# Moving the Winograd weight sums of both MLP layers from VectorE adds to accumulating DMAs issued from GpSimd

A Trainium2 kernel in raw Bass, reviewed for correctness before it was run.

## The reference

~~~python
import jax, jax.numpy as jnp
from jax import lax
import numpy as np
D_MODEL = 1024
BATCH = 1
SEQ = 512
DEPTH = 2
CHUNK = 64
N_MIXERS = 2
FOX_HEADS = 16
FOX_HEAD_DIM = D_MODEL // FOX_HEADS
FOX_Q_BLOCK = 128
FOX_IN = 3 * D_MODEL + FOX_HEADS
GLA_HEADS = 4
GLA_KEY_DIM = D_MODEL // 2
GLA_VAL_DIM = D_MODEL
GLA_DK = GLA_KEY_DIM // GLA_HEADS
GLA_DV = GLA_VAL_DIM // GLA_HEADS
GLA_GATE_RANK = 16
GLA_GATE_TAU = 16.0
GLA_IN = 2 * GLA_KEY_DIM + GLA_VAL_DIM + GLA_GATE_RANK + GLA_VAL_DIM
D_FF = 4 * D_MODEL
EPS = 1e-6
N_FOX_LAYERS = (DEPTH + 1) // 2
N_GLA_LAYERS = DEPTH // 2
kernel_name = 'fox_gla_hybrid_trunk'
def rms_norm(x, g):
    xf = x.astype(jnp.float32)
    y = xf * lax.rsqrt(jnp.mean(xf * xf, axis=-1, keepdims=True) + EPS)
    return (y * g.astype(jnp.float32)).astype(x.dtype)
def fox_mixer(h, w_in, b_f, w_out):
    B, S, _ = h.shape
    H, HD, QB = FOX_HEADS, FOX_HEAD_DIM, FOX_Q_BLOCK
    proj = h @ w_in
    q, k, v, f_logit = jnp.split(proj, [D_MODEL, 2 * D_MODEL, 3 * D_MODEL], axis=-1)
    q = q.reshape(B, S, H, HD)
    k = k.reshape(B, S, H, HD)
    v = v.reshape(B, S, H, HD)
    log_f = jax.nn.log_sigmoid((f_logit + b_f).astype(jnp.float32))
    c = jnp.cumsum(log_f, axis=1).transpose(0, 2, 1)
    nqb = S // QB
    q_blocks = q.reshape(B, nqb, QB, H, HD).transpose(1, 0, 3, 2, 4)
    cq_blocks = c.reshape(B, H, nqb, QB).transpose(2, 0, 1, 3)
    t_blocks = jnp.arange(S).reshape(nqb, QB)
    k_pos = jnp.arange(S)
    scale = HD ** -0.5
    def block(args):
        qb, cqb, tb = args
        logits = jnp.einsum('bhqd,bshd->bhqs', qb, k).astype(jnp.float32) * scale
        logits = logits + cqb[..., :, None] - c[:, :, None, :]
        mask = k_pos[None, :] <= tb[:, None]
        logits = jnp.where(mask, logits, -jnp.inf)
        p = jax.nn.softmax(logits, axis=-1)
        return jnp.einsum('bhqs,bshd->bqhd', p.astype(v.dtype), v)
    o = lax.map(block, (q_blocks, cq_blocks, t_blocks))
    o = o.transpose(1, 0, 2, 3, 4).reshape(B, S, D_MODEL)
    return o @ w_out
def gla_mixer(h, w_in, w_gate_up, b_gate, g_norm, w_out):
    B, S, _ = h.shape
    H, DK, DV, C = GLA_HEADS, GLA_DK, GLA_DV, CHUNK
    n = S // C
    proj = h @ w_in
    splits = [GLA_KEY_DIM, 2 * GLA_KEY_DIM, 2 * GLA_KEY_DIM + GLA_VAL_DIM,
              2 * GLA_KEY_DIM + GLA_VAL_DIM + GLA_GATE_RANK]
    q, k, v, z_lr, r = jnp.split(proj, splits, axis=-1)
    g = jax.nn.log_sigmoid((z_lr @ w_gate_up + b_gate).astype(jnp.float32)) / GLA_GATE_TAU
    def to_chunks(t, d):
        return t.astype(jnp.float32).reshape(B, n, C, H, d).transpose(1, 0, 3, 2, 4)
    qc = to_chunks(q, DK) * (DK ** -0.5)
    kc = to_chunks(k, DK)
    vc = to_chunks(v, DV)
    bc = jnp.cumsum(to_chunks(g, DK), axis=3)
    causal = jnp.tril(jnp.ones((C, C), dtype=bool))
    def step(state, inp):
        qj, kj, vj, bj = inp
        diff = bj[:, :, :, None, :] - bj[:, :, None, :, :]
        decay = jnp.exp(jnp.where(causal[:, :, None], diff, -jnp.inf))
        attn = jnp.einsum('bhtk,bhsk,bhtsk->bhts', qj, kj, decay)
        o = jnp.einsum('bhts,bhsv->bhtv', attn, vj) + \
            jnp.einsum('bhtk,bhkv->bhtv', qj * jnp.exp(bj), state)
        b_last = bj[:, :, -1, :]
        k_dec = kj * jnp.exp(b_last[:, :, None, :] - bj)
        state = state * jnp.exp(b_last)[..., None] + jnp.einsum('bhsk,bhsv->bhkv', k_dec, vj)
        return state, o
    state0 = jnp.zeros((B, H, DK, DV), jnp.float32)
    _, o = lax.scan(step, state0, (qc, kc, vc, bc))
    o = o.transpose(1, 0, 3, 2, 4).reshape(B, S, H, DV)
    o = o * lax.rsqrt(jnp.mean(o * o, axis=-1, keepdims=True) + EPS) * g_norm.astype(jnp.float32)
    o = o * jax.nn.silu(r.astype(jnp.float32)).reshape(B, S, H, DV)
    return o.reshape(B, S, D_MODEL).astype(h.dtype) @ w_out
def sqrelu_mlp(h, w_up, w_down):
    return jnp.square(jax.nn.relu(h @ w_up)) @ w_down
def setup_inputs(seed: int = 0) -> dict:
    key = jax.random.key(seed)
    ks = jax.random.split(key, 14)
    D = D_MODEL
    nrm = jax.random.normal
    x = nrm(ks[0], (BATCH, SEQ, D), jnp.float32)
    fox_w_in = nrm(ks[1], (N_FOX_LAYERS, D, FOX_IN), jnp.float32) * D ** -0.5
    fox_b_f = jax.random.uniform(ks[2], (N_FOX_LAYERS, FOX_HEADS), jnp.float32, 0.0, 3.0)
    fox_w_out = nrm(ks[3], (N_FOX_LAYERS, D, D), jnp.float32) * D ** -0.5
    gla_w_in = nrm(ks[4], (N_GLA_LAYERS, D, GLA_IN), jnp.float32) * D ** -0.5
    gla_w_gate_up = nrm(ks[5], (N_GLA_LAYERS, GLA_GATE_RANK, GLA_KEY_DIM), jnp.float32) * GLA_GATE_RANK ** -0.5
    gla_b_gate = 0.1 * nrm(ks[6], (N_GLA_LAYERS, GLA_KEY_DIM), jnp.float32)
    gla_norm_g = 1.0 + 0.05 * nrm(ks[7], (N_GLA_LAYERS, GLA_DV), jnp.float32)
    gla_w_out = nrm(ks[8], (N_GLA_LAYERS, GLA_VAL_DIM, D), jnp.float32) * GLA_VAL_DIM ** -0.5
    mlp_w_up = nrm(ks[9], (DEPTH, D, D_FF), jnp.float32) * D ** -0.5
    mlp_w_down = nrm(ks[10], (DEPTH, D_FF, D), jnp.float32) * D_FF ** -0.5
    norm_mix_g = 1.0 + 0.05 * nrm(ks[11], (DEPTH, D), jnp.float32)
    norm_mlp_g = 1.0 + 0.05 * nrm(ks[12], (DEPTH, D), jnp.float32)
    norm_final_g = 1.0 + 0.05 * nrm(ks[13], (D,), jnp.float32)
    return {'x': x, 'fox_w_in': fox_w_in, 'fox_b_f': fox_b_f, 'fox_w_out': fox_w_out,
            'gla_w_in': gla_w_in, 'gla_w_gate_up': gla_w_gate_up, 'gla_b_gate': gla_b_gate,
            'gla_norm_g': gla_norm_g, 'gla_w_out': gla_w_out,
            'mlp_w_up': mlp_w_up, 'mlp_w_down': mlp_w_down,
            'norm_mix_g': norm_mix_g, 'norm_mlp_g': norm_mlp_g, 'norm_final_g': norm_final_g}
def reference(x, fox_w_in, fox_b_f, fox_w_out, gla_w_in, gla_w_gate_up, gla_b_gate,
              gla_norm_g, gla_w_out, mlp_w_up, mlp_w_down, norm_mix_g, norm_mlp_g,
              norm_final_g):
    h = x
    for i in range(DEPTH):
        j = i // N_MIXERS
        hn = rms_norm(h, norm_mix_g[i])
        if i % N_MIXERS == 0:
            h = h + fox_mixer(hn, fox_w_in[j], fox_b_f[j], fox_w_out[j])
        else:
            h = h + gla_mixer(hn, gla_w_in[j], gla_w_gate_up[j], gla_b_gate[j],
                              gla_norm_g[j], gla_w_out[j])
        h = h + sqrelu_mlp(rms_norm(h, norm_mlp_g[i]), mlp_w_up[i], mlp_w_down[i])
    return rms_norm(h, norm_final_g)
_drawn_inputs = setup_inputs
def setup_inputs(seed=0):
    import zlib
    import numpy as np
    out = dict(_drawn_inputs(seed))
    spreads = {}
    factors = {'gla_b_gate': 2.983, 'gla_norm_g': 3.142}
    for name, (base, spread) in spreads.items():
        noise = np.random.default_rng([zlib.crc32(name.encode()), seed]).standard_normal(out[name].shape)
        drawn = base * np.exp(spread * noise) if base else spread * noise
        out[name] = __import__('jax').numpy.asarray(drawn.astype(out[name].dtype))
    for name, factor in factors.items():
        out[name] = (out[name] * factor).astype(out[name].dtype)
    return out
~~~

## The kernel before

This version passed the check below.

Parts that the change does not touch are left out, as marked.

~~~python
from contextlib import ExitStack
import concourse.bass as bass
from concourse import mybir
F32 = mybir.dt.float32
F32R = mybir.dt.float32r
BF16 = mybir.dt.bfloat16
I32 = mybir.dt.int32
U8 = mybir.dt.uint8
ALU = mybir.AluOpType
ACT = mybir.ActivationFunctionType
AX_X = mybir.AxisListType.X
ds = bass.ds
P = 128
S = 512
TB = S // P
D = 1024
KT = D // P
EPS = 1e-6
LO_ROW, GATE_ROWS, ONES_ROW = 32, 48, 64
DFF = 4 * D
FOX_H = 16
FOX_HD = D // FOX_H
PAIRS = FOX_H // 2
GLA_H = 4
GLA_K = D // 2
DK = GLA_K // GLA_H
DV = D // GLA_H
RANK = 16
TAU = 16.0
ROOT_D = 32.0
ROOT_DV = 16.0
assert ROOT_D ** 2 == D and ROOT_DV ** 2 == DV
LEVELS = 7
MASKED = 1e30
TRI = P * TB * (TB + 1) // 2
OFF = [P * t * (t + 1) // 2 for t in range(TB)]
SCORES = ((3, 2, 0), (2, 3, 0), (1, 4, 0), (0, 4, 2 * P))
PIECES = (tuple((t, 0, t * P) for t in range(4)),
          tuple((t, 1, (t - 1) * P) for t in range(1, 4)) + ((3, 3, 3 * P),),
          tuple((t, 2, (t - 2) * P) for t in range(2, 4)))
WIDTH = (512, 512, 256)
LEVEL_BANK = (0, 1)
QK_BANK = (0, 6)
GAIN = (0, 2, 1, 3)
SLOTS = 4
UNIT = 2048
V_U = ((0, 1), (3, 4))
QK_U = (2, 5, 6, 7, 8, 9, 10, 11)
V_BANKS = ((0, 1, 2, 3), (5, 6, 7, 1))
FOX_OUT_U = 12
MLP0_U = FOX_OUT_U + 4
GROUPS = DFF // D
WINO = GROUPS - 1
WINO_UNITS = 11
U0, U1, U2, U3, W11, T1, T2, W22, T3, W21, T4 = range(WINO_UNITS)
HI_SLOT = (0, 1, 3, 1, 2, 0, 1, 2, 0, 1, 2)
STAGE = (0, 1, 2, 0, 3, 3, 3, 0, 1, 2, 3)
LEFT_FOR = (W21 - WINO_UNITS, T4 - WINO_UNITS, U0, U2, T4 - WINO_UNITS, U1, W11, T1, T2, W22, T3)
WINO_LOADS = ((U0, 0, T3 - WINO_UNITS), (U1, 1, T3 - WINO_UNITS), (U2, 2, T4 - WINO_UNITS),
              (W11, 3, T4 - WINO_UNITS), (U3, 0, U0), (T3, 1, U1), (W21, 2, U2), (W22, 0, U3))
LOADS_PER_SLOT = (3, 2, 2, 1)
A_R1, A_S2, A_S3, A_S4, A_12, A_22, A_11, A_21 = range(8)
PRODUCTS = ((W11, A_11, 4), (T1, A_R1, 6), (T2, A_S2, 4), (W22, A_S4, 6), (T3, A_S3, 4), (W21, A_12, 2), (T4, A_22, 4))
SUMS = ((0, 0, 1), (2, 1, 1), (0, 1, -1), (0, 1, 1), (2, 1, -1), (0, 0, 1), (2, 0, 1))
HB = 2 * P
CLASSIC0_U = MLP0_U + WINO * WINO_UNITS
GLA_U = CLASSIC0_U + 8
GLA_OUT_U = GLA_U + 3 * GLA_H
MLP1_U = GLA_OUT_U + 4
CLASSIC1_U = MLP1_U + WINO * WINO_UNITS
UNITS = CLASSIC1_U + 8
GQK_U = (GLA_U, GLA_U + 4, GLA_U + 6, GLA_U + 9)
GV_U = ((GLA_U + 1, GLA_U + 2), (GLA_U + 7, GLA_U + 8))
GR_U = (GLA_U + 3, GLA_U + 5, GLA_U + 10, GLA_U + 11)
OUT_EARLY = 6
FOX_SLOT = (0, 1, 2, 3, 0, 1, 0, 1, 2, 0, 1, 2, 0, 1, 2, 3)
HEIR_OF = {4: 0, 5: 1, 6: 4, 7: 5, 8: 2, 9: 6, 10: 7, 11: 8, 12: 9, 13: 10, 14: 11, 15: 3}
LEFT_BY = {4: 1, 5: 2, 6: 5, 7: 6, 8: 5, 9: 7, 10: 8, 11: 9, 12: 10, 13: 11, 14: 12, 15: 4,
           GLA_U + 5: GLA_U + 3, GLA_U + 11: GLA_U + 9}
HALVES_OF = {1: ((7, 0),), 2: ((7, 1),), 3: ((8, 0),), 4: ((8, 1),), 5: ((9, 0),), 6: ((9, 1),), 7: ((10, 0),),
             8: ((10, 1),), 9: ((11, 0),), 10: ((11, 1),), 11: ((12, 0), (12, 1)), 12: ((13, 0), (13, 1)),
             14: ((14, 0), (14, 1))}
LOADS_AFTER = {0: (6, 8), 2: (7,), 4: (9,), 6: (10,), 8: (11,), 10: (12,), 12: (13,), 14: (14,)}
MOVES = 7
HALVED = (0, 7, 8, 9, 10, 11, 12, 13, 14)
# ... lines 86 to 105 left out
def loaded(c, slot):
    wino = (c >= CLASSIC0_U) + (c >= CLASSIC1_U)
    return sum(loads_of(u) for u in range(c + 1) if plain(u) and slot_of(u) == slot) + wino * WINO * LOADS_PER_SLOT[slot]
def wino_loaded(layer, unit):
    loads = [(u, slot) for u, slot, _ in WINO_LOADS]
    slot = dict(loads)[unit]
    of_slot = [u for u, at in loads if at == slot]
    return loaded((MLP0_U, MLP1_U)[layer] - 1, slot) + of_slot.index(unit) + 1, LOADS_PER_SLOT[slot], slot
FOX_ADDS = 0
MLP0_ADDS = FOX_ADDS + 8
WINO_ADDS = 2 * len(PRODUCTS)
MLP_ADDS = WINO_ADDS * WINO + 8
GLA_ADDS = MLP0_ADDS + MLP_ADDS
MLP1_ADDS = GLA_ADDS + 8
ADDS = MLP1_ADDS + MLP_ADDS
U_PARTS = 5
U_LAYER = U_PARTS * WINO + 8
class Steps:
    def __init__(self, eng, sem):
        self.eng, self.sem, self.n, self.turns = eng, sem, 0, 0
    def enter(self, turn, per):
        self.turns, self.per, self.at = turn * per, per, self.n
    def leave(self, turns):
# ... lines 129 to 134 left out
def fox_gla_trunk(nc, x, fox_w_in, fox_b_f, fox_w_out, gla_w_in, gla_w_gate_up, gla_b_gate,
# ... lines 136 to 146 left out
    with ExitStack() as ctx:
        def sb(name, shape, dt=F32, at=ctx):
            return at.enter_context(nc.sbuf_tensor(name, shape, dt))
        def sem(name):
            return ctx.enter_context(nc.semaphore(name))
# ... lines 152 to 221 left out
        bank = [ctx.enter_context(nc.psum_tensor(f"bank{i}", [P, S], F32)) for i in range(8)]
# ... lines 223 to 226 left out
        out_stored, fgain_scaled = sem("out_stored"), sem("fgain_scaled")
        w_loaded = [sem(f"w_loaded{s}") for s in range(SLOTS)]
        w_hi_half, w_lo_half = sem("w_hi_half"), sem("w_lo_half")
        w_hi_made, w_lo_made, w_begun = sem("w_hi_made"), sem("w_lo_made"), sem("w_begun")
        gate_hi_made, gate_lo_made, f_summed = sem("gate_hi_made"), sem("gate_lo_made"), sem("f_summed")
        pool_step, ident_made, fox_consts_made, warmed = (
            sem("pool_step"), sem("ident_made"), sem("fox_consts_made"), sem("warmed"))
        gla_filled, xor_filled, xor_made, xor_cut, masks_made = (
            sem("gla_filled"), sem("xor_filled"), sem("xor_made"), sem("xor_cut"), sem("masks_made"))
        levels_zeroed = sem("levels_zeroed")
        dve_step, act_step = sem("dve_step"), sem("act_step")
        squared, hn_made, hn_turned, hT_hi_made, hT_lo_made = (
            sem("squared"), sem("hn_made"), sem("hn_turned"), sem("hT_hi_made"), sem("hT_lo_made"))
        rstd_made, left_scaled, y_left, y_right = (
            sem("rstd_made"), sem("left_scaled"), sem("y_left"), sem("y_right"))
        mlp_scale_made, h_turned = sem("mlp_scale_made"), sem("h_turned")
        added, sum_done = sem("added"), sem("sum_done")
        t_made, s_made = sem("t_made"), sem("s_made")
        up_done, relu_made, u_made, u_hi_made, u_lo_made = (
            sem("up_done"), sem("relu_made"), sem("u_made"), sem("u_hi_made"), sem("u_lo_made"))
        f_done, f_abs, f_ln, c_made = sem("f_done"), sem("f_abs"), sem("f_ln"), sem("c_made")
        v_done, v_hi_made, v_lo_made = sem("v_done"), sem("v_hi_made"), sem("v_lo_made")
        qk_done, qk_hi_made, qk_lo_made, qk_moved = (
            sem("qk_done"), sem("qk_hi_made"), sem("qk_lo_made"), sem("qk_moved"))
        scores_done, least_made, exp_made, rinv_made = (
            sem("scores_done"), sem("least_made"), sem("exp_made"), sem("rinv_made"))
        probs_act, probs_dve = sem("probs_act"), sem("probs_dve")
        probs_turned, pT_hi_made, pT_lo_made = sem("probs_turned"), sem("pT_hi_made"), sem("pT_lo_made")
        o_done, o_hi_made, o_lo_made = sem("o_done"), sem("o_hi_made"), sem("o_lo_made")
        z_done, z_scaled = sem("z_done"), sem("z_scaled")
        only_made, wide_done, wide_copied, grstd_made = (
            sem("only_made"), sem("wide_done"), sem("wide_copied"), sem("grstd_made"))
        gq_done, gk_done, gq_copied, gk_copied = (
# ... lines 260 to 276 left out
        def flat(ap):
            return ap.rearrange("p c n -> p (c n)")
        probs, pT_hi, pT_lo = w_stage[:, 3, 0:TRI], w_hi[:, 3, 0:TRI], w_lo[:, 3, 0:TRI]
        vo_by_head = vo[:].rearrange("p i (j f d) -> p i j f d", j=TB, f=4)
        def v_part(half, j, lo):
# ... lines 282 to 312 left out
        def _(sp):
            def load(i, per, c, dst, src):
                if c < MLP0_U:
                    if c in HEIR_OF:
                        sp.wait_ge(w_lo_made, HEIR_OF[c] + 1)
                else:
                    late = {CLASSIC0_U: 1, CLASSIC0_U + 2: 1, CLASSIC1_U: 1, CLASSIC1_U + 2: 1}.get(c, 0)
                    sp.wait_ge(w_lo_made, c - SLOTS + 1 + late)
                sp.dma_start(dst, src).then_inc(w_loaded[slot_of(c)], 16)
            def rows_of(src, row, first, slot):
                return (w_stage[:, slot, :].rearrange("p (k n) -> p k n", k=KT // 2),
                        src[:, ds(row, KT // 2), first:first + S])
            def load_rows(i, per, c, src, row):
                for j in range(4):
                    load(i, per, c + j, *rows_of(src, row + (j % 2) * (KT // 2), (j // 2) * S, slot_of(c + j)))
            def load_fox(c):
# ... lines 329 to 333 left out
                elif c in QK_U:
                    pair = QK_U.index(c)
                    to = w_stage[:, slot_of(c), :].rearrange("p (k a two d) -> p k a two d", k=KT, a=2, two=2)
                    if c in HEIR_OF:
                        sp.wait_ge(w_lo_made, HEIR_OF[c] + 1)
                    for two in range(2):
                        for a in range(2):
                            first = two * D + (pair * 2 + a) * FOX_HD
                            dma = sp.dma_start(to[:, :, a, two, :], fox_in_d[:, :, first:first + FOX_HD])
                            dma.then_inc(w_loaded[slot_of(c)], 16)
                else:
                    half = 0 if c in V_U[0] else 1
# ... lines 346 to 363 left out
            def load_mlp(layer, c):
                with sp.Fori(0, WINO) as g:
                    for unit, slot, free in WINO_LOADS:
                        sp.wait_ge(w_lo_made, g * WINO_UNITS + (c + free + 1))
                        if unit < 4:
                            dma = sp.dma_start(cols(w_stage, slot, 256), up_d[layer][:, :, ds(g * D + unit * 256, 256)])
                        else:
                            two, half = {W11: (0, 0), T3: (0, 1), W21: (1, 0), W22: (1, 1)}[unit]
                            dma = sp.dma_start(w_stage[:, slot, :].rearrange("p (k n) -> p k n", k=KT // 2),
                                               down_pairs_d[layer][:, ds(g * (KT // 2), KT // 2), two,
                                                                   half * S:(half + 1) * S])
                        dma.then_inc(w_loaded[slot], 16)
                c += WINO * WINO_UNITS
                for j in range(4):
# ... lines 378 to 390 left out
            for c in range(GLA_U, GLA_OUT_U):
                if c in GQK_U:
                    a, to = GQK_U.index(c), cols(w_stage, slot_of(c), 2 * DK)
                    load(0, 0, c, to[:, :, 0:DK], gla_in_d[:, :, a * DK:(a + 1) * DK])
                    sp.dma_start(to[:, :, DK:2 * DK], gla_in_d[:, :, GLA_K + a * DK:GLA_K + (a + 1) * DK]).then_inc(
                        w_loaded[slot_of(c)], 16)
                elif c in GR_U:
                    first = 2 * GLA_K + D + RANK + GR_U.index(c) * DV
                    load(0, 0, c, cols(w_stage, slot_of(c), DV), gla_in_d[:, :, first:first + DV])
                else:
                    pair = 0 if c in GV_U[0] else 1
                    load(0, 0, c, *rows_of(gla_in_d, GV_U[pair].index(c) * (KT // 2), 2 * GLA_K + pair * S, slot_of(c)))
            load_rows(0, 0, GLA_OUT_U, gla_out_d, 0)
            load_mlp(1, MLP1_U)
            for t in range(TB - 1):
                sp.wait_ge(y_left, t + 1)
# ... lines 407 to 412 left out
        def _(pool):
            mine = Steps(pool, pool_step)
            step = mine.then
            def select(ap, op, value, base, pattern, mult=1):
                return pool.affine_select(out=ap, in_=ap, compare_op=op, fill=value, base=base,
                                          pattern=pattern, channel_multiplier=mult)
            def rsqrt(to, squares, more, columns):
                to = to[:, columns]
                step(pool.tensor_tensor(to, squares[:, columns], more[:, columns], ALU.add))
                return pool.tensor_tensor(to, to, minus_half[:, columns], ALU.pow)
            def mlp_norm(layer, n):
                pool.wait_ge(squared, n * 2 * TB + TB)
                step(pool.tensor_tensor(ss[:, 0, :], ss[:, 0, :], ss[:, 1, :], ALU.add))
                step(pool.tensor_tensor(ss[:, 0, :], ss[:, 0, :], mean_eps[:], ALU.add))
                step(pool.tensor_tensor(mlp_scale[:], ss[:, 0, :], minus_one[:], ALU.pow))
                pool.tensor_tensor(mlp_minus[:], mlp_scale[:], minus_one[:], ALU.mult).then_inc(mlp_scale_made, 1)
            def gla_norm():
                pool.wait_ge(squared, 5 * TB)
                step(pool.tensor_tensor(ss[:, 0, :], ss[:, 0, :], ss[:, 1, :], ALU.add))
                step(pool.tensor_tensor(ss[:, 0, :], ss[:, 0, :], mean_eps[:], ALU.add))
                step(pool.tensor_tensor(rstd[:], ss[:, 0, :], minus_half[:], ALU.pow))
                pool.tensor_tensor(only[:], ident[:].unsqueeze(1).to_broadcast([P, TB, P]),
                                   rstd[:].unsqueeze(2).to_broadcast([P, TB, P]), ALU.mult).then_inc(only_made, 1)
                pool.tensor_tensor(half_rstd, rstd[:], one_half[:], ALU.mult).then_inc(grstd_made, 1)
            def norm(n):
                if n:
                    pool.wait_ge(squared, n * 2 * TB)
                    step(pool.tensor_tensor(ss[:, 0, :], ss[:, 0, :], sum_eps[:], ALU.add))
                for t in range(TB):
                    pool.wait_ge(squared, n * 2 * TB + t + 1)
                    rsqrt(rstd, ss[:, 1, :], ss[:, 0, :] if n else sum_eps, slice(t, t + 1)).then_inc(rstd_made, 1)
            step(pool.memset(ident[:], 0.0))
# ... lines 445 to 449 left out
            select(ident[:], ALU.not_equal, 1.0, 0, [[-1, P]]).then_inc(ident_made, 1)
            norm(0)
            step(pool.memset(ident16[:], 0.0))
            select(ident16[:], ALU.not_equal, 1.0, 0, [[-1, P]]).then_inc(fox_consts_made, 1)
            step(pool.memset(causal16[:], 0.0))
            select(causal16[:], ALU.is_ge, MASKED, 0, [[0, 2], [-1, P]]).then_inc(fox_consts_made, 1)
            step(pool.memset(qk_scale[:], 1.0))
            pool.memset(qk_scale[0:FOX_HD, :], -FOX_HD ** -0.5).then_inc(fox_consts_made, 1)
            pool.memset(fp(qb[FOX_HD:FOX_HD + 2, :, :]), 1.0).then_inc(fox_consts_made, 1)
            mlp_norm(0, 1)
            pool.wait_ge(gate_lo_made, 1)
            pool.iota(xor, pattern=[[0, P]], base=0, channel_multiplier=1).then_inc(xor_filled, 1)
            pool.iota(other, pattern=[[1, P]], base=0, channel_multiplier=0).then_inc(xor_filled, 1)
            pool.wait_ge(xor_made, 1)
            select(xor, ALU.is_gt, 0.0, 0, [[1, P]], -1).then_inc(xor_cut, 1)
            pool.wait_ge(h_turned, 2 * KT)
            pool.memset(gup[:], 0.0).then_inc(gla_filled, 1)
            pool.memset(root[:], 1.0).then_inc(gla_filled, 1)
            pool.memset(zT[:], 1.0).then_inc(gla_filled, 1)
            gla_norm()
            step(pool.memset(restart[:], 1.0))
            pool.memset(restart[:, :, 0:1], 0.0).then_inc(gla_filled, 1)
            pool.memset(ql[:], 0.0).then_inc(levels_zeroed, 1)
            pool.memset(kl[:], 0.0).then_inc(levels_zeroed, 1)
            for a in range(GLA_H):
                pool.wait_ge(tail_exp, a + 1)
                pool.wait_ge(gk_copied, a + 1)
                pool.tensor_tensor(tail[:], tail[:], by_block(gk[:])[:, 0:TB - 1, :], ALU.mult).then_inc(ktail_made, 1)
                pool.wait_ge(through_made, a + 1)
                pool.wait_ge(gq_copied, a + 1)
                pool.tensor_tensor(flat(since[:]), flat(since[:]), gq[:], ALU.mult).then_inc(qsince_made, 1)
                for j in range(2):
                    two = slice(2 * j, 2 * j + 2)
                    pool.wait_ge(go_squared, a * TB + (2 * j + 2))
                    step(rsqrt(orstd, oss, mean_eps, two))
                    pool.tensor_tensor(orstd[:, two], orstd[:, two], half_rstd[:, two], ALU.mult).then_inc(orstd_made, 1)
            mlp_norm(1, 3)
            norm(4)
        @block.scalar
        def _(act):
            mine = Steps(act, act_step)
            for t in range(1, TB, 2):
                act.dma_start(h[:, t, :], x_d[t]).then_inc(x_loaded[t], 16)
            for j, g in enumerate((norm_mix_g, norm_mlp_g)):
                act.dma_start(gain_rows[16 * j:16 * j + 16, :],
                              g.rearrange("l (k p) -> (l k) p", p=P)).then_inc(gain_loaded, 16)
            act.wait_ge(ident_made, 1)
            act.activation(warm, ident[:, 0:1], ACT.Square).then_inc(warmed, 1)
            def split_hi(i, per, c):
                slot = slot_of(c)
                act.wait_ge(w_loaded[slot], loaded(c, slot) * 16)
                if c in LEFT_BY:
                    act.wait_ge(w_begun, LEFT_BY[c] + 1)
                elif c >= MLP0_U:
                    late = {CLASSIC0_U + 1: 1, CLASSIC0_U + 2: 1, CLASSIC1_U + 1: 1, CLASSIC1_U + 2: 1}.get(c, 0)
                    act.wait_ge(w_begun, c - SLOTS + 2 + late)
                if c == FOX_OUT_U + 3:
                    act.wait_ge(o_done, FOX_H)
                act.activation(w_hi[:, slot, :], w_stage[:, slot, :], ACT.Copy).then_inc(w_hi_made, 1)
            def wino_hi(layer, g, unit):
                c = (MLP0_U, MLP1_U)[layer]
                act.wait_ge(w_begun, g * WINO_UNITS + (c + LEFT_FOR[unit] + 1))
                if unit in (T1, T2, T3, T4):
                    act.wait_ge(t_made, g * 4 + (layer * 4 * WINO + (T1, T3, T2, T4).index(unit) + 1))
                else:
                    count, per, slot = wino_loaded(layer, unit)
                    act.wait_ge(w_loaded[slot], g * (16 * per) + 16 * count)
                act.activation(w_hi[:, HI_SLOT[unit], :], w_stage[:, STAGE[unit], :], ACT.Copy).then_inc(w_hi_made, 1)
            def first_up_hi(layer):
                c = (MLP0_U, MLP1_U)[layer]
                act.wait_ge(w_loaded[0], 16 * wino_loaded(layer, U0)[0])
                act.wait_ge(w_begun, c + LEFT_FOR[U0] + 1)
                act.activation(w_hi[:, 0, :], w_stage[:, 0, :], ACT.Copy).then_inc(w_hi_made, 1)
            def split_hi_half(c, half):
                slot = slot_of(c)
                part = slice(half * UNIT // 2, (half + 1) * UNIT // 2)
                if half == 0:
                    act.wait_ge(w_loaded[slot], loaded(c, slot) * 16)
                    if c in LEFT_BY:
                        act.wait_ge(w_begun, LEFT_BY[c] + 1)
                act.activation(w_hi[:, slot, part], w_stage[:, slot, part],
                               ACT.Copy).then_inc(w_hi_made if half else w_hi_half, 1)
            def turned_norm():
# ... lines 533 to 572 left out
            def mlp(layer, c):
# ... lines 574 to 582 left out
                def hi(g, j, first, last, of_sums):
                    if of_sums:
                        act.wait_ge(s_made, g * 4 + (layer * 4 * WINO + j + 1))
                    else:
                        act.wait_ge(u_made, g * 8 + (tiles + 2 * j + 2))
                    act.activation(u_parts(0, j, first, last), raw_parts(j, first, last), ACT.Copy).then_inc(u_hi_made, 1)
                act.wait_ge(squared, (3 + 4 * layer) * TB)
                with act.Fori(0, WINO) as g:
# ... lines 591 to 611 left out
                    count, per, slot = wino_loaded(layer, U0)
                    act.wait_ge(w_loaded[slot], g * (16 * per) + 16 * (count + per))
                    act.wait_ge(w_begun, g * WINO_UNITS + (c_next + LEFT_FOR[U0] + 1))
                    act.activation(w_hi[:, HI_SLOT[U0], :], w_stage[:, STAGE[U0], :], ACT.Copy).then_inc(w_hi_made, 1)
                c += WINO * WINO_UNITS
                tiles, parts = tiles + 8 * WINO, parts + U_PARTS * WINO
                split_hi(0, 0, c + 1)
                split_hi(0, 0, c + 2)
                for j in range(8):
                    if not (layer == 1 and j >= 5):
                        split_hi(0, 0, c + j + 3)
                    if layer == 1 and j == 5:
                        act.wait_ge(w_lo_made, c + 5)
                        act.dma_start(fgain, norm_final_g.partition_broadcast(P)).then_inc(fgain_loaded, 16)
                        act.wait_ge(fgain_loaded, 16)
# ... lines 627 to 681 left out
            def keep_o(h):
                act.wait_ge(o_done, h + 1)
                rows = slice(h % 2 * FOX_HD, (h % 2 + 1) * FOX_HD)
                act.activation(o_part(h, 0), bank[1][rows, :], ACT.Copy).then_inc(o_hi_made, 1)
            split_hi(0, 0, 3)
            keep_v(0)
# ... lines 688 to 852 left out
        def _(pe):
            def tile(out, w, x, before=None, begins=False):
                for k in range(KT):
                    if before:
# ... lines 857 to 862 left out
                return a
            def block_of_tokens(out, t, w, x, ks, first, last, begins=False, before=None):
                for m, k in enumerate(ks):
                    if before:
# ... lines 867 to 878 left out
            def gate_tile(b, which, before):
# ... lines 880 to 894 left out
                return a
            def unit(i, per, c, shape=None, first=0):
                return [(cols(w, slot_of(c), shape, first) if shape else
                         w[:, slot_of(c), :].rearrange("p (k n) -> p k n", k=KT // 2)) for w in (w_hi, w_lo)]
            def split_of(i, per, c):
                pe.wait_ge(w_lo_made, i * per + (c + 1))
            def turn_norm():
                for t in range(TB):
# ... lines 903 to 926 left out
            def ready_late(n, adds, early):
# ... lines 928 to 932 left out
                return before
            def add_rows(i, per, c, x, ready_rows, early=False, between=None, done=0):
                for half in range(2):
                    for kg in range(2):
# ... lines 937 to 952 left out
            def mlp(layer, c, adds, early=False):
# ... lines 954 to 958 left out
                def product(g, n):
# ... lines 960 to 965 left out
                    for k in range(KT // 2):
# ... lines 967 to 970 left out
                        for t in range(2):
# ... lines 972 to 980 left out
                            if k == KT // 2 - 1:
                                a.then_inc(sum_done, 1)
                def wino(g, first=None):
                    for unit in range(4):
                        split_of(g, WINO_UNITS, c + unit)
# ... lines 986 to 1026 left out
            def ready_v(k):
# ... lines 1028 to 1030 left out
                elif k == 2:
                    pe.wait_ge(w_lo_made, 1)
            def project_qk(h, ks):
                c, to = QK_U[h // 2], bank[qk_bank(h)][:]
# ... lines 1035 to 1144 left out
            turn_right(2, GLA_ADDS, False)
            def project_gqk(a, part, ks, before=None):
                first = QK_BANK[0] if a == 0 else QK_BANK[1]
                w = [x[:, :, part * DK:(part + 1) * DK] for x in unit(0, 0, GQK_U[a], 2 * DK)]
# ... lines 1149 to 1261 left out
            mm.then_inc(wide_done, 1)
            gate_tile(3, 1, lambda k: None).then_inc(z_done, 1)
            pe.wait_ge(gup_loaded, 48)
            pe.wait_ge(z_scaled, 1)
# ... lines 1266 to 1370 left out
            turn_right(3, MLP1_ADDS, False)
            mlp(1, MLP1_U, MLP1_ADDS)
        @block.vector
        def _(dve):
            mine = Steps(dve, dve_step)
            def split_lo(i, per, c):
                slot = slot_of(c)
                dve.wait_ge(w_hi_made, i * per + (c + 1))
                dve.tensor_tensor(w_lo[:, slot, :], w_stage[:, slot, :], fp(w_hi[:, slot, :]),
                                  ALU.subtract).then_inc(w_lo_made, 1)
            def wino_lo(layer, g, unit):
                c = (MLP0_U, MLP1_U)[layer]
                dve.wait_ge(w_hi_made, g * WINO_UNITS + (c + unit + 1))
                unit %= WINO_UNITS
                to, at = HI_SLOT[unit], STAGE[unit]
                dve.tensor_tensor(w_lo[:, to, :], w_stage[:, at, :], fp(w_hi[:, to, :]), ALU.subtract).then_inc(w_lo_made, 1)
            def wino_sum(layer, g, unit):
                c = (MLP0_U, MLP1_U)[layer]
                to, other, need, kept = {T1: (3, 1, T3, W11), T3: (1, 0, W22, None), T2: (3, 0, None, T1),
                                         T4: (3, 2, W21, T2)}[unit]
                if need is not None:
                    count, per, slot = wino_loaded(layer, need)
                    dve.wait_ge(w_loaded[slot], g * (16 * per) + 16 * count)
                if kept is not None:
                    dve.wait_ge(w_lo_made, g * WINO_UNITS + (c + kept + 1))
                else:
                    dve.wait_ge(t_made, g * 4 + (layer * 4 * WINO + 1))
                dve.tensor_tensor(w_stage[:, to, :], w_stage[:, to, :], w_stage[:, other, :], ALU.add).then_inc(t_made, 1)
            def split_lo_half(c, half):
                slot = slot_of(c)
                part = slice(half * UNIT // 2, (half + 1) * UNIT // 2)
                if half:
                    dve.wait_ge(w_hi_made, c + 1)
                else:
                    dve.wait_ge(w_hi_half, HALVED.index(c) + 1)
                dve.tensor_tensor(w_lo[:, slot, part], w_stage[:, slot, part], fp(w_hi[:, slot, part]),
                                  ALU.subtract).then_inc(w_lo_made if half else w_lo_half, 1)
            def first_norm(t):
                dve.wait_ge(rstd_made, t + 1)
                dve.tensor_scalar(hn[:, t, :], h[:, t, :], rstd[:, t:t + 1], ROOT_D, ALU.mult,
                                  ALU.mult).then_inc(hn_made, 1)
            def scale_left(t):
                dve.wait_ge(fgain_scaled, 1)
# ... lines 1414 to 1429 left out
            def late_lo(n, ks, early):
                for k in ks:
                    dve.wait_ge(hT_hi_made, n * KT + k + 1)
                    dve.scalar_tensor_tensor(out=hT_lo[:, k, :], in0=bank[turn_bank(k, early)][:],
                                             scalar=gain[:, GAIN[n], k:k + 1], in1=fp(hT_hi[:, k, :]),
                                             op0=ALU.mult, op1=ALU.subtract).then_inc(hT_lo_made, 1)
            def add(half, t, count, early=False, scaled=False):
                dve.wait_ge(sum_done, count)
                to = h[:, t, half * S:(half + 1) * S]
                got = bank[sum_bank(half, t, early)][:]
                if scaled:
                    dve.scalar_tensor_tensor(out=to, in0=got, scalar=mlp_scale[:, t:t + 1], in1=to, op0=ALU.mult,
                                             op1=ALU.add).then_inc(added, 1)
                else:
                    dve.tensor_tensor(to, got, to, ALU.add).then_inc(added, 1)
            def add_slots(i, per, c, adds, ends=False, splits=4, early=False, late=None, scaled=False,
                          out_of=None):
                for j in range(4):
# ... lines 1448 to 1464 left out
            def mlp(layer, c, adds):
                tiles, parts = layer * 8 * GROUPS, layer * U_LAYER
                def sums(g, j):
# ... lines 1468 to 1471 left out
                    mine.then(dve.tensor_tensor(s2, r1, a11, ALU.subtract))
                    dve.tensor_tensor(s4, a12, s2, ALU.add).then_inc(s_made, 1)
                def lo(g, j, first, last, part):
                    dve.wait_ge(u_hi_made, g * U_PARTS + (parts + part))
                    dve.tensor_tensor(u_parts(1, j, first, last), raw_parts(j, first, last),
                                      fp(u_parts(0, j, first, last)), ALU.subtract).then_inc(u_lo_made, 1)
                def collect(g, n):
# ... lines 1479 to 1481 left out
                    for t in range(2):
                        dve.wait_ge(sum_done, g * WINO_ADDS + (adds + 2 * n + t + 1))
                        to = h[:, first + t, half * S:(half + 1) * S]
                        scale = (mlp_scale if sign > 0 else mlp_minus)[:, first + t:first + t + 1]
                        dve.scalar_tensor_tensor(out=to, in0=bank[PRODUCTS[n][2] + t][:], scalar=scale, in1=to,
                                                 op0=ALU.mult, op1=ALU.add).then_inc(added, 1)
                with dve.Fori(0, WINO) as g:
                    mine.enter(g, 8)
                    wino_lo(layer, g, U1)
                    wino_lo(layer, g, U2)
                    sums(g, 0)
                    lo(g, 0, A_R1, A_11 + 1, 1)
                    sums(g, 1)
                    wino_lo(layer, g, U3)
                    lo(g, 1, A_R1, A_11 + 1, 2)
                    wino_lo(layer, g, W11)
                    wino_sum(layer, g, T1)
                    wino_lo(layer, g, T1)
                    sums(g, 2)
                    wino_sum(layer, g, T3)
                    lo(g, 2, A_R1, A_11 + 1, 3)
                    wino_sum(layer, g, T2)
                    lo(g, 3, A_12, A_11 + 1, 4)
                    sums(g, 3)
                    lo(g, 3, A_R1, A_S4 + 1, 5)
                    wino_lo(layer, g, T2)
                    dve.wait_ge(mlp_scale_made, layer + 1)
                    collect(g, 0)
                    wino_lo(layer, g, W22)
                    collect(g, 1)
                    wino_lo(layer, g, T3)
                    collect(g, 2)
                    wino_sum(layer, g, T4)
                    wino_lo(layer, g, W21)
                    collect(g, 3)
                    wino_lo(layer, g, T4)
                    collect(g, 4)
                    wino_lo(layer, g, WINO_UNITS + U0)
                    collect(g, 5)
                    collect(g, 6)
                mine.leave(WINO)
                if layer == 0:
                    make_masks()
                c += WINO * WINO_UNITS
                tiles, parts, adds = tiles + 8 * WINO, parts + U_PARTS * WINO, adds + WINO_ADDS * WINO
                split_lo(0, 0, c + 1)
                split_lo(0, 0, c + 2)
                for j in range(4):
                    split_lo(0, 0, c + j + 3)
                    for t in (2 * j, 2 * j + 1):
# ... lines 1532 to 1536 left out
                        dve.tensor_tensor(u_lo[:, t, :], u_sq[:, t % 4, :], fp(u_hi[:, t, :]),
                                          ALU.subtract).then_inc(u_lo_made, 1)
                add_slots(0, 0, c + 4, adds, bool(layer), 1 if layer else 4, False, None if layer else 2, True)
                if layer == 0:
                    late_lo(2, range(KT // 2, KT), False)
            def make_masks():
                dve.wait_ge(xor_filled, 2)
                dve.tensor_tensor(xor, xor, other, ALU.bitwise_xor).then_inc(xor_made, 1)
                dve.wait_ge(xor_cut, 1)
                for lv in range(1, LEVELS + 1):
                    half = P >> lv
                    mine.then(dve.tensor_scalar(ge[:], xor, float(half), None, ALU.is_ge))
                    dve.scalar_tensor_tensor(out=masks[:, lv - 1, :], in0=xor, scalar=float(2 * half), in1=ge[:],
                                             op0=ALU.is_lt, op1=ALU.mult).then_inc(masks_made, 1)
# ... lines 1551 to 1572 left out
            def normalise(h):
# ... lines 1574 to 1576 left out
                for t in (3, 2):
                    part = probs[:, OFF[t]:OFF[t] + (t + 1) * P]
                    dve.tensor_scalar(part, part, rinv[:, t:t + 1], None, ALU.mult).then_inc(probs_dve, 1)
            def keep_pT(h):
                for m, w in enumerate(WIDTH):
# ... lines 1582 to 1584 left out
            def keep_o(h):
                dve.wait_ge(o_hi_made, h + 1)
                rows, other = (slice(a * FOX_HD, (a + 1) * FOX_HD) for a in (h % 2, 1 - h % 2))
                mine.then(dve.tensor_tensor(o_part(h, 1), bank[1][rows, :], fp(o_part(h, 0)), ALU.subtract))
                dve.tensor_tensor(o_part(h, 1), bank[1][other, :], fp(o_part(h, 1)), ALU.add).then_inc(o_lo_made, 1)
            split_lo(0, 0, 3)
            keep_v(0)
            split_lo(0, 0, 4)
            dve.wait_ge(f_done, 1)
            mine.then(dve.tensor_copy(fg[:, 0, :], bank[4][0:FOX_H, :]))
            dve.tensor_tensor(fg[:, 1, :], bank[4][LO_ROW:GATE_ROWS, :], fg[:, 0, :], ALU.add).then_inc(f_summed, 1)
            dve.wait_ge(f_abs, 1)
            mine.then(dve.tensor_scalar(fg[:, 1, :], fg[:, 1, :], bf_col[:, 0:1], 0.0, ALU.add, ALU.min))
# ... lines 1598 to 1643 left out
            def gates(a):
# ... lines 1645 to 1647 left out
                dve.wait_ge(gla_filled, 4)
                dve.tensor_tensor_scan(gb[:, a, :], flat(restart[:]), gb[:, a, :], 0.0, ALU.mult, ALU.add).then_inc(gb_made, 1)
            def differences(a, lv):
                half = P >> lv
# ... lines 1652 to 1692 left out
            def states(a):
                dve.wait_ge(kv_done, a + 1)
                dve.tensor_copy(state[:, 0, :], bank[2][:, 0:DV]).then_inc(state_made, 1)
                for c in range(1, TB - 1):
                    dve.wait_ge(through_made, a + 1)
                    dve.wait_ge(state_made, a * (TB - 1) + c)
                    dve.scalar_tensor_tensor(out=state[:, c, :], in0=state[:, c - 1, :], scalar=through[:, c:c + 1],
                                             in1=bank[2 + c // 2][:, (c % 2) * DV:(c % 2 + 1) * DV],
                                             op0=ALU.mult, op1=ALU.add).then_inc(state_made, 1)
            def outputs(a):
                dve.wait_ge(silu_made, a * 2 + 2)
# ... lines 1704 to 1715 left out
            for a in range(GLA_H):
                dve.wait_ge(g_abs, a + 1)
                dve.tensor_scalar(gb[:, a, :], bank[4 + a][:], 0.0, None, ALU.min).then_inc(g_min, 1)
            keep_qk(0)
            gates(0)
# ... lines 1721 to 1856 left out
_INS = ['x', 'fox_w_in', 'fox_b_f', 'fox_w_out', 'gla_w_in', 'gla_w_gate_up', 'gla_b_gate', 'gla_norm_g',
        'gla_w_out', 'mlp_w_up', 'mlp_w_down', 'norm_mix_g', 'norm_mlp_g', 'norm_final_g']
_OUTS = [((1, S, D), 'float32')]
def kernel(**inputs):
# ... lines 1861 to 1866 left out
    for name in _INS:
        a = _np.ascontiguousarray(inputs[name])
        arrays[f"in_{name}_dram"] = a
        args.append(nc.dram_tensor(f"in_{name}_dram", a.shape, _mybir.dt.from_np(a.dtype), kind="ExternalInput").ap())
    for i, (shape, dtype) in enumerate(_OUTS):
        dt = _mybir.dt.from_np(_np.dtype(dtype))
        args.append(nc.dram_tensor(f"out_{i}_dram", shape, dt, kind="ExternalOutput").ap())
# ... lines 1874 to 1878 left out
~~~

## The change

The four Winograd weight combinations T1 to T4 were built on VectorE by adding staged weight blocks in SBUF. This version builds them with DMAs on the GpSimd queue that add the needed block of `mlp_w_down` from DRAM straight onto the staged block, which takes four full-width adds per trip off VectorE. Each combination gets its own semaphore, raised by 16 per DMA, and ScalarE waits on it before making the high half. GpSimd runs the new `weight_sums` once per layer, three trips each, beside its other work.

~~~diff
--- before.py
+++ after.py
@@ -240,9 +240,10 @@
         rstd_made, left_scaled, y_left, y_right = (
             sem("rstd_made"), sem("left_scaled"), sem("y_left"), sem("y_right"))
         mlp_scale_made, h_turned = sem("mlp_scale_made"), sem("h_turned")
         added, sum_done = sem("added"), sem("sum_done")
-        t_made, s_made = sem("t_made"), sem("s_made")
+        t_made = {unit: sem(name) for unit, name in ((T1, "t1_made"), (T2, "t2_made"), (T3, "t3_made"), (T4, "t4_made"))}
+        s_made = sem("s_made")
         up_done, relu_made, u_made, u_hi_made, u_lo_made = (
             sem("up_done"), sem("relu_made"), sem("u_made"), sem("u_hi_made"), sem("u_lo_made"))
         f_done, f_abs, f_ln, c_made = sem("f_done"), sem("f_abs"), sem("f_ln"), sem("c_made")
         v_done, v_hi_made, v_lo_made = sem("v_done"), sem("v_hi_made"), sem("v_lo_made")
@@ -425,8 +426,26 @@
                 step(pool.tensor_tensor(ss[:, 0, :], ss[:, 0, :], ss[:, 1, :], ALU.add))
                 step(pool.tensor_tensor(ss[:, 0, :], ss[:, 0, :], mean_eps[:], ALU.add))
                 step(pool.tensor_tensor(mlp_scale[:], ss[:, 0, :], minus_one[:], ALU.pow))
                 pool.tensor_tensor(mlp_minus[:], mlp_scale[:], minus_one[:], ALU.mult).then_inc(mlp_scale_made, 1)
+            def weight_sums(layer):
+                c = (MLP0_U, MLP1_U)[layer]
+                def rows(g, two, half):
+                    return down_pairs_d[layer][:, g * (KT // 2):(g + 1) * (KT // 2), two, half * S:(half + 1) * S]
+                def add(slot, src, unit):
+                    pool.dma_start(w_stage[:, slot, :].rearrange("p (k n) -> p k n", k=KT // 2), src,
+                                   accum_op=ALU.add).then_inc(t_made[unit], 16)
+                for g in range(WINO):
+                    first = c + g * WINO_UNITS
+                    count, per, slot = wino_loaded(layer, T3)
+                    pool.wait_ge(w_loaded[slot], 16 * (g * per + count))
+                    add(1, rows(g, 1, 1), T3)
+                    pool.wait_ge(w_lo_made, first + W11 + 1)
+                    add(3, rows(g, 0, 1), T1)
+                    pool.wait_ge(w_lo_made, first + T1 + 1)
+                    add(3, rows(g, 1, 1), T2)
+                    pool.wait_ge(w_lo_made, first + T2 + 1)
+                    add(3, rows(g, 1, 0), T4)
             def gla_norm():
                 pool.wait_ge(squared, 5 * TB)
                 step(pool.tensor_tensor(ss[:, 0, :], ss[:, 0, :], ss[:, 1, :], ALU.add))
                 step(pool.tensor_tensor(ss[:, 0, :], ss[:, 0, :], mean_eps[:], ALU.add))
@@ -461,8 +480,9 @@
             pool.iota(xor, pattern=[[0, P]], base=0, channel_multiplier=1).then_inc(xor_filled, 1)
             pool.iota(other, pattern=[[1, P]], base=0, channel_multiplier=0).then_inc(xor_filled, 1)
             pool.wait_ge(xor_made, 1)
             select(xor, ALU.is_gt, 0.0, 0, [[1, P]], -1).then_inc(xor_cut, 1)
+            weight_sums(0)
             pool.wait_ge(h_turned, 2 * KT)
             pool.memset(gup[:], 0.0).then_inc(gla_filled, 1)
             pool.memset(root[:], 1.0).then_inc(gla_filled, 1)
             pool.memset(zT[:], 1.0).then_inc(gla_filled, 1)
@@ -483,8 +503,9 @@
                     pool.wait_ge(go_squared, a * TB + (2 * j + 2))
                     step(rsqrt(orstd, oss, mean_eps, two))
                     pool.tensor_tensor(orstd[:, two], orstd[:, two], half_rstd[:, two], ALU.mult).then_inc(orstd_made, 1)
             mlp_norm(1, 3)
+            weight_sums(1)
             norm(4)
         @block.scalar
         def _(act):
             mine = Steps(act, act_step)
@@ -509,9 +530,9 @@
             def wino_hi(layer, g, unit):
                 c = (MLP0_U, MLP1_U)[layer]
                 act.wait_ge(w_begun, g * WINO_UNITS + (c + LEFT_FOR[unit] + 1))
                 if unit in (T1, T2, T3, T4):
-                    act.wait_ge(t_made, g * 4 + (layer * 4 * WINO + (T1, T3, T2, T4).index(unit) + 1))
+                    act.wait_ge(t_made[unit], g * 16 + 16 * (layer * WINO + 1))
                 else:
                     count, per, slot = wino_loaded(layer, unit)
                     act.wait_ge(w_loaded[slot], g * (16 * per) + 16 * count)
                 act.activation(w_hi[:, HI_SLOT[unit], :], w_stage[:, STAGE[unit], :], ACT.Copy).then_inc(w_hi_made, 1)
@@ -1383,20 +1404,8 @@
                 dve.wait_ge(w_hi_made, g * WINO_UNITS + (c + unit + 1))
                 unit %= WINO_UNITS
                 to, at = HI_SLOT[unit], STAGE[unit]
                 dve.tensor_tensor(w_lo[:, to, :], w_stage[:, at, :], fp(w_hi[:, to, :]), ALU.subtract).then_inc(w_lo_made, 1)
-            def wino_sum(layer, g, unit):
-                c = (MLP0_U, MLP1_U)[layer]
-                to, other, need, kept = {T1: (3, 1, T3, W11), T3: (1, 0, W22, None), T2: (3, 0, None, T1),
-                                         T4: (3, 2, W21, T2)}[unit]
-                if need is not None:
-                    count, per, slot = wino_loaded(layer, need)
-                    dve.wait_ge(w_loaded[slot], g * (16 * per) + 16 * count)
-                if kept is not None:
-                    dve.wait_ge(w_lo_made, g * WINO_UNITS + (c + kept + 1))
-                else:
-                    dve.wait_ge(t_made, g * 4 + (layer * 4 * WINO + 1))
-                dve.tensor_tensor(w_stage[:, to, :], w_stage[:, to, :], w_stage[:, other, :], ALU.add).then_inc(t_made, 1)
             def split_lo_half(c, half):
                 slot = slot_of(c)
                 part = slice(half * UNIT // 2, (half + 1) * UNIT // 2)
                 if half:
@@ -1494,14 +1503,11 @@
                     sums(g, 1)
                     wino_lo(layer, g, U3)
                     lo(g, 1, A_R1, A_11 + 1, 2)
                     wino_lo(layer, g, W11)
-                    wino_sum(layer, g, T1)
                     wino_lo(layer, g, T1)
                     sums(g, 2)
-                    wino_sum(layer, g, T3)
                     lo(g, 2, A_R1, A_11 + 1, 3)
-                    wino_sum(layer, g, T2)
                     lo(g, 3, A_12, A_11 + 1, 4)
                     sums(g, 3)
                     lo(g, 3, A_R1, A_S4 + 1, 5)
                     wino_lo(layer, g, T2)
@@ -1510,9 +1516,8 @@
                     wino_lo(layer, g, W22)
                     collect(g, 1)
                     wino_lo(layer, g, T3)
                     collect(g, 2)
-                    wino_sum(layer, g, T4)
                     wino_lo(layer, g, W21)
                     collect(g, 3)
                     wino_lo(layer, g, T4)
                     collect(g, 4)
~~~

## The check

The check is the build for the chip, then a run in the instruction-level simulator with its race detector on. The run must end, and the outputs must be finite and agree with the reference within bounds. The ways it can end:

A. it passes
B. a data race: two accesses to the same memory (SBUF, PSUM or DRAM) that nothing orders, a PSUM bank conflict among them
C. a semaphore race: a wait that different increments can meet, or an increment or clear that is not ordered with a wait and can change what the wait sees
D. deadlock or hang: instructions wait on each other for ever, whether the build finds the cycle, the simulator stops, or the run times out
E. NaN or inf turns up in an output or on the way
F. wrong values: finite, but they differ from the reference by more than the check allows
G. a read of memory that was never written or still holds another tile's data, or an access out of bounds
H. the build refuses the kernel: no space, an operand or instruction that the hardware rules do not allow, or a check of the builder such as low-precision accumulation
I. the chip stops the program with an error

## The review, before the run

**Algebra.** The old adds gave T1 = W11+W12, T3 = W12+W22, T2 = T1+W22 and T4 = T2+W21. The new calls add `rows(g, 0, 1)` = W12 and `rows(g, 1, 1)` = W22 to slot 3, `rows(g, 1, 1)` to slot 1, and `rows(g, 1, 0)` = W21 to slot 3. These are the same sums in the same order. The source slices match the SP loads in shape and layout.

**Operand rules.** The Trainium skill's DMA page allows accumulation only on the GpSimd (software-descriptor) path, and `pool.dma_start(..., accum_op=ALU.add)` uses it. The destination is the same view that SP fills. No cast is visible.

**Slot 1.** SP loads raw W12 after U1's low half. GpSimd waits `w_loaded[slot]` at `16 * (g * per + count)`, with per = 2, before adding. ScalarE then waits on `t_made[T3]`. The next U1 load waits for T3's low half. This is ordered. T1 no longer reads slot 1, so T3 may safely be added before T1.

**Slot 3.** T1 waits for W11's `w_lo_made`, T2 for T1's, and T4 for T2's. Each low half follows its high half, so both readers of the old contents are finished. The next W11 load waits for T4's low half. The accumulating DMA's read-modify-write therefore never overlaps another access to these bytes.

**Semaphore counts.** `t_made[unit]` rises by 16 per trip. ScalarE waits for `g * 16 + 16 * (layer * WINO + 1)`, which is 16, 32, 48 in layer 0 and 64, 80, 96 in layer 1. One DMA per semaphore is in flight at a time, so no partial count can satisfy a wait.

**Position of `weight_sums(1)`.** It follows `mlp_norm(1, 3)`, which needs only the squares taken before the second MLP. DVE's layer 1 loop waits for that scale anyway. This placement is safe.

**Position of `weight_sums(0)`.** This place deserves the least trust. GpSimd's program there reads:

- `pool.wait_ge(xor_made, 1)`
- `select(xor, ...).then_inc(xor_cut, 1)`
- `weight_sums(0)`

The increment of `xor_made` is in `make_masks()` on DVE: `dve.tensor_tensor(xor, xor, other, ALU.bitwise_xor).then_inc(xor_made, 1)`. DVE calls it in `mlp` only after the Winograd loop: `mine.leave(WINO)`, then `if layer == 0: make_masks()`. GpSimd therefore cannot issue its first weight sum until DVE has finished all three trips of layer 0.

Trip g = 0 with c = MLP0_U = 16 goes as follows:

1. DVE makes the low halves of U1, U2, U3 and W11, so `w_lo_made` reaches 21. It then enters `wino_lo(layer, g, T1)`, which waits `w_hi_made` ≥ 16 + 5 + 1 = 22.
2. ScalarE raises the 22nd `w_hi_made` in `wino_hi` for T1, after waiting `t_made[T1]` ≥ 16. That semaphore is still 0.
3. Only GpSimd's `add(3, rows(g, 0, 1), T1)` raises it, and GpSimd is held at `xor_made` ≥ 1.
4. `xor_made` needs DVE to leave the loop in which step 1 is stuck.

The cycle is DVE → ScalarE → GpSimd → DVE. Nothing outside can break it: GpSimd's instruction stream is in order, and no other increment of `xor_made` is visible. TensorE stalls for the T1 product, and SP stalls for slots that are never released. The old kernel was free of this because DVE made T1 itself, and GpSimd's `xor_made` wait held up nothing the loop needed. Calling `weight_sums(0)` before the `xor_made` wait, for example after the two iotas that raise `xor_filled`, would break the cycle.

**Other failures first.** No new DMA is issued before the stall, so neither a race nor a wrong value can come from the sums. Three extra semaphores look affordable. A build refusal of the accumulating DMA is the only earlier candidate.

Chances: A 3%, B 2%, C 1%, D 90%, E 0.5%, F 1%, G 0.5%, H 1.5%, I 0.5%.

Forecast: D.

## The result

The version deadlocked.

~~~text
DeadlockException: Deadlock detected!
simulate(): machine quiescent with 43 timeline(s) still parked — deadlock:
  core 0 I-1331: parked on SemWait { wait: SyncWait { sync_type: semaphore, id: 151, ant_name: Some("t1_made"), wait_mode: sem_ge_reg, wait_value: None, wait_reg: Some("Activation_tmp_1328") }, receive_overhead_ns: 8 }
  core 0 I-1333: parked on DeviceAcquire { device: Engine { engine: Activation, component: WAIT_STAGE }, role: OTHER, parts: DeviceParts { mask: 65535, mode: 0 } }
  core 0 I-3805: parked on DeviceAcquire { device: Engine { engine: PE, component: WAIT_STAGE }, role: OTHER, parts: DeviceParts { mask: 65535, mode: 0 } }
  core 0 I-3805: parked on SemWait { wait: SyncWait { sync_type: semaphore, id: 160, ant_name: Some("u_lo_made"), wait_mode: sem_ge_imm, wait_value: Some(3), wait_reg: None }, receive_overhead_ns: 29 }
  core 0 I-3806: parked on DeviceAcquire { device: Engine { engine: PE, component: WAIT_STAGE }, role: OTHER, parts: DeviceParts { mask: 65535, mode: 0 } }
  core 0 I-3807: parked on DeviceAcquire { device: Engine { engine: PE, component: WAIT_STAGE }, role: OTHER, parts: DeviceParts { mask: 65535, mode: 0 } }
  core 0 I-3808: parked on DeviceAcquire { device: Engine { engine: PE, component: WAIT_STAGE }, role: OTHER, parts: DeviceParts { mask: 65535, mode: 0 } }
  core 0 I-3809: parked on DeviceAcquire { device: Engine { engine: PE, component: WAIT_STAGE }, role: OTHER, parts: DeviceParts { mask: 65535, mode: 0 } }
  core 0 I-3810: parked on DeviceAcquire { device: Engine { engine: PE, component: WAIT_STAGE }, role: OTHER, parts: DeviceParts { mask: 65535, mode: 0 } }
  core 0 I-3811: parked on DeviceAcquire { device: Engine { engine: PE, component: WAIT_STAGE }, role: OTHER, parts: DeviceParts { mask: 65535, mode: 0 } }
  core 0 I-3812: parked on DeviceAcquire { device: Engine { engine: PE, component: WAIT_STAGE }, role: OTHER, parts: DeviceParts { mask: 65535, mode: 0 } }
  core 0 I-3819: parked on DeviceAcquire { device: Engine { engine: PE, component: WAIT_STAGE }, role: OTHER, parts: D
~~~

## The repair

A later version passed the same check. Against the failing version:

~~~diff
--- before.py
+++ after.py
@@ -473,21 +473,21 @@
             step(pool.memset(causal16[:], 0.0))
             select(causal16[:], ALU.is_ge, MASKED, 0, [[0, 2], [-1, P]]).then_inc(fox_consts_made, 1)
             step(pool.memset(qk_scale[:], 1.0))
             pool.memset(qk_scale[0:FOX_HD, :], -FOX_HD ** -0.5).then_inc(fox_consts_made, 1)
             pool.memset(fp(qb[FOX_HD:FOX_HD + 2, :, :]), 1.0).then_inc(fox_consts_made, 1)
             mlp_norm(0, 1)
             pool.wait_ge(gate_lo_made, 1)
             pool.iota(xor, pattern=[[0, P]], base=0, channel_multiplier=1).then_inc(xor_filled, 1)
             pool.iota(other, pattern=[[1, P]], base=0, channel_multiplier=0).then_inc(xor_filled, 1)
+            weight_sums(0)
             pool.wait_ge(xor_made, 1)
             select(xor, ALU.is_gt, 0.0, 0, [[1, P]], -1).then_inc(xor_cut, 1)
-            weight_sums(0)
             pool.wait_ge(h_turned, 2 * KT)
             pool.memset(gup[:], 0.0).then_inc(gla_filled, 1)
             pool.memset(root[:], 1.0).then_inc(gla_filled, 1)
             pool.memset(zT[:], 1.0).then_inc(gla_filled, 1)
             gla_norm()
             step(pool.memset(restart[:], 1.0))
             pool.memset(restart[:, :, 0:1], 0.0).then_inc(gla_filled, 1)
             pool.memset(ql[:], 0.0).then_inc(levels_zeroed, 1)
             pool.memset(kl[:], 0.0).then_inc(levels_zeroed, 1)
~~~

## Why

**The fault.** `weight_sums(0)` was placed on GpSimd behind a wait that only the end of the loop it serves can satisfy. GpSimd's code order in the failing version is:

- `pool.wait_ge(xor_made, 1)`
- `select(xor, ALU.is_gt, 0.0, 0, [[1, P]], -1).then_inc(xor_cut, 1)`
- `weight_sums(0)`

VectorE's code order in `mlp` for layer 0 is the loop `with dve.Fori(0, WINO) as g:`, then `mine.leave(WINO)`, then `make_masks()`. The only visible increment of `xor_made` is inside `make_masks()`. Inside the loop, `wino_lo(layer, g, T1)` stands before `sums(g, 2)` and `lo(g, 2, A_R1, A_11 + 1, 3)`.

**The arithmetic, trip g = 0, c = MLP0_U = 16.** Units U0 to W11 bring `w_hi_made` and `w_lo_made` to 21 each. VectorE at T1 needs `w_hi_made` ≥ 16 + 5 + 1 = 22. ScalarE raises the 22nd in `wino_hi`, after `act.wait_ge(t_made[unit], g * 16 + 16 * (layer * WINO + 1))`, which is 16 here. Only GpSimd's T1 accumulating DMA raises `t1_made`, and GpSimd stands earlier, at `xor_made`. So VectorE waits for ScalarE, ScalarE for GpSimd, and GpSimd for VectorE to leave the loop.

**The message.** I-1331 on Activation is parked on `t1_made`. Its wait value is in a register and is not printed, but no sum has been issued, so it can only be the first trip's 16. I-3805 on PE is parked on `u_lo_made` ≥ 3. Among the printed increments `lo` gives five per trip from zero, so 3 is the third of layer 0's first trip. VectorE makes that one in `lo(g, 2, A_R1, A_11 + 1, 3)`, after `wino_lo(layer, g, T1)`. Both entries fit VectorE being held at T1. The other Activation and PE entries printed are instructions queued for the engines' wait stage.

In the kernel before, VectorE made the four sums itself with `wino_sum`. GpSimd's `xor_made` wait then held nothing that the loop needed.

**The repair.** The later version moves one line: `weight_sums(0)` now stands after the two iotas and before `pool.wait_ge(xor_made, 1)`.

- GpSimd reaches the T3 add with only a wait on `w_loaded`, and the T1 add with `w_lo_made` ≥ 16 + 4 + 1 = 21. VectorE supplies that 21 in `wino_lo(layer, g, W11)`, which precedes T1.
- T2 waits for `w_lo_made` ≥ 22 and T4 for ≥ 23. Each follows the previous sum's low half.
- After the third trip VectorE runs `make_masks()`. It finds `xor_filled` at 2 from the iotas above the call, and raises `xor_made`. GpSimd is then at that wait and answers with `xor_cut`.

This removes the cycle; it does not merely quiet the check. The repaired version passed the same check, with values compared.

**What the repair left as it was.** The accumulating DMAs, the four-semaphore dictionary, the ScalarE wait formula, the removal of `wino_sum` and the place of `weight_sums(1)` are unchanged by the repair. The `xor_made` wait and its `select` are also the same lines, only later in order.

**What is not settled.** The printed message breaks off before any VectorE or GpSimd entry, so their exact parking places come from the code. The ScalarE loop and PE product lines are partly left out.

## On a chip

It would hang on a chip too. The Trainium skill's page "Debugging Trainium Hangs" names an unsatisfiable set of semaphore waits as a cause of kernel hangs, and the wait cycle here lies in the kernel's own code order and does not depend on timing. No chip run is shown.

## The review in hindsight

The review named the cause and the letter. The deciding step was to place `weight_sums(0)` in GpSimd's program order and then ask where `xor_made` is raised: "GpSimd therefore cannot issue its first weight sum until DVE has finished all three trips of layer 0." The move it suggested, calling `weight_sums(0)` after the two iotas and ahead of the `xor_made` wait, is the repair that passed.

One detail was stated without support: "TensorE stalls for the T1 product". The tool shows PE parked on `u_lo_made` ≥ 3. VectorE's order shows why that count is not reached: `lo(g, 2, A_R1, A_11 + 1, 3)`, which makes the third increment, stands after the blocked `wino_lo(layer, g, T1)`. `PRODUCTS` also lists W11 before T1, so PE may well have stopped in the W11 product, though those lines are left out. The forecast did not depend on it.

## What to carry to other kernels

When work inside a loop moves from one engine to another, read the receiving engine's stream above the insertion point and list every wait there. For each such wait, find the increment and check that the raising engine can reach it without the moved work. A wait that was harmless while no work behind it fed the loop becomes a deadlock if its increment stands after that loop, on an engine that the missing work holds inside the loop. Correct counts and buffer order inside the moved code do not show this.
